# A change to a kernel

A Trainium2 kernel in Tile. Each change is traced through the code before it is run; then its result is given, and at the end why.

## The inputs

From the reference program:

~~~python
D_MODEL = 2048
BATCH = 1
SEQ = 256
DEPTH = 1
HEAD_DIM = 64
Q_BLOCK = 128
RMS_EPS = 1e-6
MASK_VALUE = -1e30
ALIBI_MAX_EXP = 8.0
FOX_HEADS = 7
NSA_HEADS = 8
NSA_KV_GROUPS = 2
NSA_CMP_LEN = 32
NSA_CMP_STRIDE = 16
NSA_SEL_BLOCK = 64
NSA_TOP_N = 16
NSA_WINDOW = 512
NSA_FORCE_SCORE = 1e4
DIL_CONFIGS = ((128, 1), (512, 4), (2048, 16))
DIL_HEADS_PER_GROUP = 3
DIL_HEADS = DIL_HEADS_PER_GROUP * len(DIL_CONFIGS)
DIFF_HEADS = 4
DIFF_QK_DIM = 64
DIFF_V_DIM = 2 * DIFF_QK_DIM
MIX_WIDTH = (FOX_HEADS + NSA_HEADS + DIL_HEADS) * HEAD_DIM + DIFF_HEADS * DIFF_V_DIM
D_FF = ((8 * D_MODEL + 3 * 256 - 1) // (3 * 256)) * 256
NSA_KV = NSA_KV_GROUPS * HEAD_DIM
N_IN = sum(w for _, w in IN_SPLITS)
CHUNK = 64
N_MEM = 256
NORM_EPS = 1e-6
NEG_INF = -1e30
A_HEADS = 8
A_HEAD_DIM = 128
A_WIDTH = A_HEADS * A_HEAD_DIM
A_LEFT_CHUNKS = 8
A_BAND = (A_LEFT_CHUNKS + 1) * CHUNK
REL_CLIP = 128
B_HEADS = 16
B_HEAD_DIM = 64
B_WIDTH = B_HEADS * B_HEAD_DIM
DECAY_LORA = 64
def setup_inputs(seed=0):
    out = dict(first_inputs(seed))
    for name, value in second_inputs(seed + 1).items():
        if name != "x":
            out[name + "_2"] = value
    return out
def setup_inputs(seed=0):
    import zlib
    import numpy as np
    out = dict(_drawn_inputs(seed))
    spreads = {}
    factors = {'norm_mix_g': 8.0,
     'norm_ffn_g': 7.757,
     'fox_f_bias': 3.138,
     'nsa_cmp_pos': 6.67,
     'diff_lambda': 3.861,
     'diff_subln_g': 8.0,
     'a_q_g_2': 8.0,
     'a_k_g_2': 8.0,
     'b_mu_w_2': 64.0,
     'b_k_k_2': 64.0,
     'b_k_a_2': 11.862,
     'b_ln_b_2': 22.434,
     'mem_norm_g_2': 8.0,
     'c_q_g_2': 8.0,
     'c_k_g_2': 8.0,
     'a_rel_bias_2': 8.0,
     'b_w2_2': 5.679,
     'b_ln_w_2': 4.788}
    for name, (base, spread) in spreads.items():
        noise = np.random.default_rng([zlib.crc32(name.encode()), seed]).standard_normal(out[name].shape)
        drawn = base * np.exp(spread * noise) if base else spread * noise
        out[name] = jnp.asarray(drawn.astype(out[name].dtype))
    for name, factor in factors.items():
        out[name] = (out[name] * factor).astype(out[name].dtype)
    return out
~~~

## The kernel

This version passes the check below. Parts that the changes do not touch are left out, as marked.

~~~python
import heapq
from collections import deque
from contextlib import ExitStack
import numpy as np
import concourse.bass as bass
import concourse.tile as tile
from concourse import mybir
from concourse._compat import with_exitstack
F32 = mybir.dt.float32
F32R = mybir.dt.float32r
AF = mybir.ActivationFunctionType
OP = mybir.AluOpType
AX = mybir.AxisListType
PSUM = bass.MemoryType.PSUM
D = 2048
S = 256
NT = D // 128
N_IN = 5919
D_FF = 5632
N2 = 16512
NEG = -1e30
EM05 = float(np.exp(-0.5))
FOX_Q, FOX_K, FOX_V = 0, 448, 896
NSA_Q, CMP_K, CMP_V, SLC_K, SLC_V, WIN_K, WIN_V = 1351, 1863, 1991, 2119, 2247, 2375, 2503
DIL_Q, DIL_K, DIL_V = 2655, 3231, 3807
DIF_Q, DIF_K, DIF_V = 4383, 4895, 5407
def shape_constants():
# ... lines 28 to 31 left out
    def table(slope, ok):
        return np.where(ok, -np.float32(slope) * dist, np.float32(NEG)).astype(np.float32)
    def slopes(n):
        return (2.0 ** (-8.0 * np.arange(1, n + 1) / n)).astype(np.float32)
    tabs = [table(0.0, causal)]
    tabs += [table(s, causal) for s in slopes(8)]
    for h, s in enumerate(slopes(9)):
        win, dil = ((128, 1), (512, 4), (2048, 16))[h // 3]
        tabs.append(table(s, causal & (dist % dil == 0) & (dist <= win)))
    tabs += [table(s, causal) for s in slopes(4)]
    tabs = np.stack(tabs)
# ... lines 43 to 45 left out
    cons["ident"] = np.eye(128)
    cons["ones"] = np.ones((128, 128))
    cons["bones"] = (c64[:, None] == c64[None, :])
    cons["anti"] = np.eye(128)[::-1]
    same = c64[:, None] == c64[None, :]
# ... lines 51 to 56 left out
    for b in (16, 32):
        lm.append((s64[:, None] // (2 * b) == t64[None, :] // (2 * b))
                  & (s64[:, None] // b % 2 == 0) & (t64[None, :] // b % 2 == 1))
    cons["lmask"] = np.concatenate(lm, 1)
    cons["qeye"] = np.tile(np.eye(16).reshape(1, 256), (128, 1))
# ... lines 62 to 65 left out
    cons["vmask"] = (i[:, None] // 16 == np.arange(8)[None, :])
    ctab = np.full((128, 2, 8, 16), NEG)
    cm = np.zeros((128, 2, 16))
    for qt in range(2):
        tq = qt * 128 + np.arange(128)
        dc = (tq[:, None] - (np.arange(15) * 16 + 31)[None, :]).astype(np.float32)
        for h, s in enumerate(slopes(8)):
            ctab[:, qt, h, :15] = np.where(dc >= 0, -s * dc, NEG)
        cm[:, qt, :15] = dc >= 0
    cons["ctab"] = ctab.reshape(128, 256)
    cons["cmask"] = cm.reshape(128, 32)
    out, off = [], {}
    for phase in PHASES:
        cols, parts = 0, []
        for k in phase:
            v = np.asarray(cons[k], np.float32)
            off[k] = (cols, v.shape[1])
            cols += v.shape[1]
            parts.append(v)
        out.append(np.ascontiguousarray(np.concatenate(parts, 1), np.float32))
    return tabs, out, off
PHASES = (("ident", "ones", "bones", "anti"),
          ("trif", "vmask", "ctab", "cmask"),
          ("sel7",),
          ("tri", "gmask", "lmask"),
          ("qeye",))
TABS, CONST, COFF = shape_constants()
BUFS = {"q": 12, "dt": 6, "e": 8, "pt": 4, "tab": 3, "b2": 3, "tq": 1}
SLOTS = 52
WB = {"W": 3, "Wh": 3, "Wl": 3}
AT = {"fox": 8, "nsa": 10, "dil": 8, "diff": 4, "pre": 4, "solve": 20, "a": 5, "c": 2}
ADA_START = ((0, 4), (1, 5), (2, 6), (3, 7))
ADA_FIRST = 4
XS_AT = 2
EARLY = [[(FOX_Q, 128), (FOX_Q + 128, 128)], [(FOX_K, 128), (FOX_K + 128, 128)],
         [(FOX_Q + 256, 128), (FOX_K + 256, 128)],
         [(FOX_Q + 384, 64), (DIL_Q + 512, 64), (FOX_K + 384, 64), (DIL_K + 512, 64)],
         [(CMP_K, 128), (CMP_V, 128)],
         [(NSA_Q, 64), (NSA_Q + 256, 64), (NSA_Q + 64, 64), (NSA_Q + 320, 64)],
         [(NSA_Q + 128, 64), (NSA_Q + 384, 64), (NSA_Q + 192, 64), (NSA_Q + 448, 64)],
         [(SLC_K, 128), (WIN_K, 128)],
         [(DIL_Q, 128), (DIL_Q + 128, 128)], [(DIL_K, 128), (DIL_K + 128, 128)],
         [(DIL_Q + 256, 128), (DIL_Q + 384, 128)], [(DIL_K + 256, 128), (DIL_K + 384, 128)]]
AHEAD = (0, 4, 2, 0)
ADA_RATE = 1.4
RATES = (0.5, 0.8, 0.8, 0.8, 1.0)
SUMMED = (14, 14)
NARROW = {"start"}
HEADS = (0, 1, 2, 3, 4, 5, 7, 11, 8, 12, 9, 13, 10, 14, 15, 18, 16, 19, 17, 20, 21, 22, 6, 23)
ROWS = {"w_out": np.concatenate([np.arange(64 * h, 64 * h + 64) for h in HEADS] + [np.arange(1536, 2048)])}
class Tiles:
    def __init__(self, n, make):
        self.n, self.make, self.made = n, make, {}
    def __len__(self):
        return self.n
    def __getitem__(self, k):
        if k not in self.made:
            self.made[k] = self.make(k)
        return self.made[k]
class Build:
    def __init__(self, ctx, tc, I, out):
        self.tc, self.nc, self.I, self.out = tc, tc.nc, I, out
        P = lambda name, bufs, **k: ctx.enter_context(tc.tile_pool(name=name, bufs=bufs, **k))
# ... lines 129 to 133 left out
        self.pd = P("pdense", 4, space=PSUM)
        self.pp = P("pside", 4, space=PSUM)
        self.dp = P("dram", 1, space=bass.MemoryType.DRAM)
        self.todo, self.seq = [], 0
        self.bg, self.credit, self.rate, self.chunks = deque(), 0.0, 0.0, 0
        self.C = {}
        self.packed = {w: [[], 0] for w in WEIGHTS}
        self.at = 0
        self.active = []
        self.parts = {}
        self.sq = {}
        self.turn = 0
    def slot(self, shape=(128, 512), dt=F32):
        return self.sp.tile(list(shape), dt, name="s", tag="s")
    def tmp(self, shape=(128, 256), tag="q"):
        return self.tp.tile(list(shape), F32, name=tag, tag=tag, bufs=BUFS[tag])
    def pin(self, ins):
        self.tc.keep_in_program_order(ins)
    def tiny(self, n, p=128):
        t = self.yp.tile([128, 32], F32, name="y", tag="y")
        return t[:p, :n]
    def ps(self, name="ps"):
        return self.pp.tile([128, 512], F32, name="ps", tag="p")
    def mm(self, out, lhsT, rhs, start=True, stop=True):
        self.nc.tensor.matmul(out, lhsT, rhs, start=start, stop=stop)
    def tr(self, out, in_, p0=0):
        n = in_.shape[0]
        self.nc.tensor.transpose(out, in_, self.ident[p0:p0 + n, p0:p0 + n])
    def load(self, dst, src):
        self.pin(self.nc.sync.dma_start(dst, src))
    def rsqrt(self, out, x, t):
        v = self.nc.vector
        self.nc.scalar.activation(out, x, AF.Abs_reciprocal_sqrt)
        v.scalar_tensor_tensor(t, out, -0.5, out, op0=OP.mult, op1=OP.mult)
        v.tensor_tensor(t, t, x, op=OP.mult)
        v.scalar_tensor_tensor(out, t, 1.5, out, op0=OP.add, op1=OP.mult)
    def split(self, out, src):
        self.nc.scalar.copy(out[:, :256], src)
        self.nc.vector.tensor_tensor(out[:, 256:], src, out[:, :256], op=OP.subtract)
    def split_scaled(self, src, g):
        x = self.slot(dt=F32R)
        self.nc.scalar.activation(x[:, :256], src, AF.Copy, scale=g)
        self.nc.vector.scalar_tensor_tensor(x[:, 256:], src, g, x[:, :256], op0=OP.mult, op1=OP.subtract)
        return x
    def total(self, ps):
        if self.narrow:
            return ps[:, :256]
        t = self.tmp(tag="dt")
        self.nc.scalar.copy(t, ps[:, 256:512])
        self.nc.vector.tensor_tensor(t, ps[:, :256], t, op=OP.add)
        return t
    def comb(self, ps, out, scale=1.0):
        nc = self.nc
        if self.narrow:
            nc.scalar.activation(out, ps[:, :256], AF.Copy, scale=scale)
        elif scale == 1.0:
            t = self.tmp(tag="dt")
            nc.scalar.copy(t, ps[:, 256:512])
            nc.vector.tensor_tensor(out, ps[:, :256], t, op=OP.add)
        else:
            t = self.tmp(tag="dt")
            nc.scalar.activation(t, ps[:, 256:512], AF.Copy, scale=scale)
            nc.vector.scalar_tensor_tensor(out, ps[:, :256], scale, t, op0=OP.mult, op1=OP.add)
    def later(self, n, fn):
        self.seq += 1
        heapq.heappush(self.todo, (self.at + n, self.seq, fn))
    def begin(self, fn):
        self.active.append(fn())
        self.advance(self.active[-1])
    def advance(self, task):
        if next(task, self) is self:
            self.active.remove(task)
    def step(self):
        self.at += 1
        for task in list(self.active):
            self.advance(task)
        while self.todo and self.todo[0][0] <= self.at:
            self.begin(heapq.heappop(self.todo)[2])
    def drain(self):
        while self.todo or self.active:
            self.step()
    def wait(self, ready):
        while not ready():
            yield
    def trickle(self, rate):
        self.credit += rate
        while self.credit >= 1 and self.bg:
            self.credit -= 1
            self.bg.popleft()()
        if not self.bg:
            self.credit = 0
    def settle(self, n):
        while self.chunks < n:
            self.bg.popleft()()
    def piece(self, w, row0, segs, k0, nk, ncols):
        nc = self.nc
        W = self.wp.tile([128, 1024], F32, name="W", bufs=WB["W"])
        Wh = self.wp.tile([128, 1024], F32R, name="Wh", bufs=WB["Wh"])
        Wl = self.wp.tile([128, 1024], F32R, name="Wl", bufs=WB["Wl"])
        nc.sync.dma_start(W[:, :nk * ncols], self.pack(w, row0 + k0 * 128, nk, segs))
        n = nk * ncols
        nc.scalar.copy(Wh[:, :n], W[:, :n])
        nc.vector.tensor_tensor(Wl[:, :n], W[:, :n], Wh[:, :n], op=OP.subtract)
        r = lambda t: t[:, :n].rearrange("p (k c) -> p k c", k=nk)
        return r(Wh), r(Wl)
    def whole(self, w, row0, segs, k0, nk, ncols):
        name = ("W", "Wh", "Wl")[self.turn % 3]
        self.turn += 1
        W = self.wp.tile([128, 1024], F32, name=name, bufs=WB[name])
        self.nc.sync.dma_start(W[:, :nk * ncols], self.pack(w, row0 + k0 * 128, nk, segs))
        return W[:, :nk * ncols].rearrange("p (k c) -> p k c", k=nk)
    def unit_b(self, X, w, segs, evacs, row0=0, full=False):
        nb = len(evacs)
        K = len(X)
        first, part = self.parts.pop((w, tuple(segs)), (0, None))
        if part is not None:
            evacs = [self.add_part(part[:, b * 256:b * 256 + 256], evacs[b]) for b in range(nb)]
        ps = [self.pd.tile([128, 512], F32, name="pd", tag="pd") for _ in range(nb)]
        kp = 1024 // (128 * nb)
        for k0 in range(first, K, kp):
            nk = min(kp, K - k0)
            if full:
                W = self.whole(w, row0, segs, k0, nk, 128 * nb)
            else:
                Wh, Wl = self.piece(w, row0, segs, k0, nk, 128 * nb)
            tiles = [(b, k0 + j, slice(b * 128, b * 128 + 128), j) for b in range(nb) for j in range(nk)]
            for b, k, c, j in tiles:
                if full:
                    self.mm(ps[b][:, :256], W[:, j, c], X[k], k == 0, k == K - 1)
                elif self.narrow:
                    self.mm(ps[b][:, :256], Wh[:, j, c], X[k][:, :256], k == first, False)
                    self.mm(ps[b][:, :256], Wh[:, j, c], X[k][:, 256:], False, False)
                else:
                    self.mm(ps[b], Wh[:, j, c], X[k], k == first, False)
            for b, k, c, j in () if full else tiles:
                self.mm(ps[b][:, :256], Wl[:, j, c], X[k][:, :256], False, k == K - 1)
            if k0 + nk == K:
                for b in range(nb):
                    evacs[b](ps[b])
            self.trickle(self.rate)
            self.step()
    def ahead(self, X, w, segs):
        part = self.slot()
        copy = lambda b: lambda ps: self.nc.scalar.copy(part[:, b * 256:b * 256 + 256], ps[:, :256])
        self.unit_b(X, w, segs, [copy(0), copy(1)])
        self.parts[w, tuple(segs)] = len(X), part
    def add_part(self, part, evac):
        def f(ps):
            self.nc.vector.tensor_tensor(ps[:, :256], ps[:, :256], part, op=OP.add)
            evac(ps)
        return f
    def unit_a(self, X, w, segs, n, evac, full=False):
        K = len(X)
        ps = [self.pd.tile([128, 512], F32, name="pd", tag="pd") for _ in range(2)]
        kp = 1024 // n
        for k0 in range(0, K, kp):
            nk = min(kp, K - k0)
            if full:
                W = self.whole(w, 0, segs, k0, nk, n)
# ... lines 293 to 308 left out
    def pack(self, w, row0, nk, segs, flip=False):
        cols = sum(n for _, n in segs)
        off = self.packed[w][1]
        self.packed[w][0].append((row0, nk, tuple(segs), flip))
        self.packed[w][1] += 128 * nk * cols
        return self.I[w][off:off + 128 * nk * cols].rearrange("(p c) -> p c", p=128)
    def setup(self):
        nc, I = self.nc, self.I
        con = self.cp.tile([128, CONST[0].shape[1]], F32, name="con")
        nc.sync.dma_start(con, I["const0"])
        self.C.update({k: con[:, o:o + n] for k, (o, n) in COFF.items() if k in PHASES[0]})
        self.ident = self.C["ident"]
        self.ones = self.C["ones"]
    def consts(self, n):
        w = CONST[n].shape[1]
        for a in range(0, w, 512):
            t = self.slot()
            b = min(a + 512, w)
            self.load(t[:, :b - a], self.I[f"const{n}"][:, a:b])
            for k in PHASES[n]:
                o, c = COFF[k]
                if a <= o < b:
                    self.C[k] = t[:, o - a:o - a + c]
    def ada_setup(self):
# ... lines 333 to 335 left out
        nc.scalar.activation(t, c, AF.Tanh, scale=0.5)
        nc.vector.scalar_tensor_tensor(t, t, 1.0, c, op0=OP.add, op1=OP.mult)
        self.cact = self.cp.tile([128, 16], F32, name="cact")
        nc.vector.tensor_scalar(self.cact, t, 0.5, None, op0=OP.mult)
        self.mod = self.cp.tile([128, 96], F32, name="mod")
        crow = self.tmp((128, 2, 1024), tag="tq")
        self.crow = [crow[:, a] for a in range(2)]
        for a in range(4):
# ... lines 344 to 347 left out
            p = self.ps()
            self.mm(p, self.ones, d)
            nc.scalar.copy(self.crow[a // 2][:, a % 2 * 512:a % 2 * 512 + 512], p)
    def ada_queue(self, chunks):
        for group in chunks:
            st = {n: {} for n in group}
            for k in range(8):
                for n in group:
                    self.bg.append(lambda n=n, k=k, st=st: self.ada_piece(n, k, st[n]))
    def ada_done(self, n, p):
        self.nc.vector.tensor_tensor(self.mod[:, 4 * n:4 * n + 4], p, self.adab[:, 4 * n:4 * n + 4], op=OP.add)
        self.chunks += 1
    def ada_piece(self, n, k, st):
# ... lines 361 to 364 left out
        W = self.tmp((128, 1024), tag="b2")
        self.load(W, self.pack("ada_w", half * 1024, 8, [(f * 128, 128)], True))
        nc.vector.scalar_tensor_tensor(W, W, 1.0, self.crow[half], op0=OP.mult, op1=OP.mult, accum_out=acc[:, k:k + 1])
        if k == 7:
            a = acc.rearrange("p (f x) -> p f x", x=2)
# ... lines 370 to 372 left out
    def load_feat(self, src):
        ts = []
        for j in range(8):
            t = self.slot()
            self.load(t, src[j])
            ts.append(t)
        return ts
    def feat_rstd(self, ts):
        nc, v = self.nc, self.nc.vector
        acc = None
# ... lines 383 to 397 left out
    def column(self, r, name):
        p = self.ps()
        o = self.cp.tile([128, 2], F32, name=name)
        for t in range(2):
            self.mm(p[:, t:t + 1], r[0:1, t * 128:t * 128 + 128], self.ones[0:1, 0:1])
        self.nc.vector.tensor_copy(o, p[:, :2])
        return o
    def start(self):
        self.narrow = "start" in NARROW
        nc, I = self.nc, self.I
        self.setup()
        w = PARW
        cols = self.cp.tile([128, w], F32, name="cols")
# ... lines 411 to 413 left out
        self.V = o = {}
        at = 192
# ... lines 416 to 424 left out
        def scaled(k):
            x = half(pairs, k)
            nc.scalar.activation(x, half(mem, k), AF.Copy, scale=par[:, 80 + k:81 + k])
            return x
        X = Tiles(NT, scaled)
# ... lines 430 to 432 left out
        v.tensor_scalar(o["aqg"], o["aqg"], 128.0 ** -0.5, None, op0=OP.mult)
        v.tensor_scalar(o["cqg"], o["cqg"], 1.0 / 16.0, None, op0=OP.mult)
        v.tensor_scalar(o["subln"], o["subln"], 1.0 - 0.2, None, op0=OP.mult)
        self.ka1 = self.cp.tile([128, 8], F32, name="ka1")
        v.tensor_scalar(self.ka1, o["ka"], -1.0, 1.0, op0=OP.mult, op1=OP.add)
        self.mk_d = self.dp.tile([8, 128, 256], F32, name="mk_d")
        self.mv_d = self.dp.tile([2, 128, 1024], F32, name="mv_d")
# ... lines 440 to 463 left out
        def mv_evac(n):
            def f(t, ps):
                y = self.slot()
                nc.scalar.activation(y, ps, AF.Copy, scale=rm[:, t:t + 1])
                nc.gpsimd.dma_start(self.mv_d[t][:, n * 512:(n + 1) * 512], y)
            return f
# ... lines 470 to 479 left out
        A = self.tiny(16)
# ... lines 481 to 497 left out
    def scores(self, heads):
        nc, v = self.nc, self.nc.vector
        ps = [self.ps() for _ in heads]
        for lo, hi, q0 in ((0, 256, 128), (256, 384, 0)):
# ... lines 502 to 508 left out
        for p, (_, _, tab, _) in zip(ps, heads):
# ... lines 510 to 521 left out
        return out
    def weigh(self, e, f):
        for a, (lo, hi) in enumerate(((0, 256), (256, 384))):
            self.nc.scalar.activation(e[:, lo:hi], e[:, lo:hi], AF.Copy, scale=f[:, a:a + 1])
    def pt(self, e):
        p = self.ps()
        self.tr(p[:, 0:128], e[:, 256:384])
        self.tr(p[:, 128:256], e[:, 0:128])
        self.tr(p[:, 256:384], e[:, 128:256])
        t = self.tmp((128, 384), tag="pt")
        self.nc.scalar.copy(t, p[:, :384])
        return t
    def pv(self, heads, start=True, stop=True):
        for o, v0, v1, t in heads:
            self.mm(o, v0, t[:, 0:256], start, False)
        for o, v0, v1, t in heads:
            self.mm(o[:, 128:256], v1, t[:, 256:384], False, stop)
    def halves(self, p, heads):
        return [p[64 * a:64 * a + 64, :256] for a in range(len(heads))]
    def table(self, n):
        t = self.tmp((128, 256), tag="tab")
        self.load(t, self.I["tabs"][n])
        return t
    def put(self, t, ps, rows=slice(0, 128)):
        if self.O[t] is None:
            self.O[t] = self.slot(dt=F32R)
        o = self.O[t][rows]
        self.nc.scalar.copy(o[:, :256], ps[rows, :256])
        self.nc.vector.tensor_tensor(o[:, 256:], ps[rows, :256], o[:, :256], op=OP.subtract)
    def recip(self, s):
        r = self.tiny(s.shape[1])
        self.nc.vector.reciprocal(r, s)
        return r
    def fox_heads(self, hs):
        tab = self.table(0)
        yield from self.wait(lambda: self.ncum is not None)
        es = []
        for e, m, sm in self.scores([(self.hq[h], self.hk[h], tab, (self.sel7[h], self.ncum[h % 2])) for h in hs]):
# ... lines 560 to 562 left out
        ts = [self.pt(e) for e in es]
# ... lines 564 to 566 left out
        self.pv([(o, fv(0, h), fv(1, h), t) for o, h, t in zip(self.halves(p, hs), hs, ts)])
# ... lines 568 to 609 left out
    def nsa_gates(self):
        nc = self.nc
        g = self.cp.tile([128, 48], F32, name="gates")
        for t in range(2):
            nc.scalar.activation(g[:, 24 * t:24 * t + 24], self.nv[t][:, 256:280], AF.Tanh, scale=0.5)
        nc.vector.tensor_scalar(g, g, 0.5, 0.5, op0=OP.mult, op1=OP.add)
        self.gate = g.rearrange("p (t h b) -> p t h b", t=2, b=3)
    def nsa_compress(self):
        nc, v, I = self.nc, self.nc.vector, self.I
# ... lines 619 to 622 left out
        for kv in range(2):
            w1 = self.tmp((128, 1024), tag="b2") if kv else self.wp.tile([128, 1024], F32, name="W", bufs=WB["W"])
# ... lines 625 to 652 left out
        nc.scalar.activation(y, y, AF.Tanh, scale=float(np.sqrt(2.0 / np.pi)))
# ... lines 654 to 691 left out
        sm = self.tiny(16)
        v.tensor_reduce(sm, e3, axis=AX.X, op=OP.add)
# ... lines 694 to 707 left out
    def nsa_heads(self, j):
# ... lines 709 to 712 left out
        es = []
# ... lines 714 to 723 left out
        ts = [[self.pt(e) for e in pair] for pair in es]
        yield from self.wait(lambda: self.pct is not None)
        yield
        p = self.ps()
# ... lines 728 to 734 left out
    def dil_triples(self, run, pairs):
        nc, v = self.nc, self.nc.vector
        M = {i: self.tiny(6) for i in run}
        Z = {i: self.tiny(6) for i in run}
        es = {}
# ... lines 740 to 777 left out
    def diff_lam(self):
# ... lines 779 to 788 left out
        self.nlam = self.cp.tile([128, 1], F32, name="nlam")
# ... lines 790 to 793 left out
        tab = self.table(18 + h)
        es, fs = [], []
        yield
        rows = (slice(0, 64), slice(64, 128))
        for e, _, sm in self.scores([(self.fq[h][s], self.fk[h][s], tab, None) for s in rows]):
# ... lines 799 to 802 left out
        for a, (lo, hi) in enumerate(((0, 256), (256, 384))):
# ... lines 804 to 824 left out
    def mixer(self):
        self.narrow = "mixer" in NARROW
        I, X = self.I, self.X
# ... lines 828 to 835 left out
        slots = {}
        def dest(kind, scale):
            s = slots.get(kind)
            if s is None or s[1] == 2:
                s = slots[kind] = [self.slot(), 0]
            d = s[0][:, s[1] * 256:s[1] * 256 + 256]
            s[1] += 1
            return d, (lambda ps: self.comb(ps, d, scale))
        def block(segs, kind, scale=1.0):
            d, ev = dest(kind, scale)
            return d, ev, segs
        def pair(b0, b1):
            self.unit_b(X, w, b0[2] + b1[2], [b0[1], b1[1]])
            return b0[0], b1[0]
# ... lines 850 to 860 left out
        def keep(dst, n):
            def f(t, ps):
                dst[t] = self.slot()
                self.nc.scalar.copy(dst[t][:, :n], ps)
            return f
# ... lines 866 to 920 left out
    def residual(self, f, g, ss=None, gain=None):
        nc = self.nc
        def ev(ps):
            h = self.h[f]
            nc.vector.scalar_tensor_tensor(h, self.total(ps), g[:, f:f + 1], h, op0=OP.mult, op1=OP.add)
            if ss is None:
                return
            self.square_sum(ss, 0, f, h, 1.0)
            if gain is not None:
                self.square_sum(ss, 1, f, h, gain[:, f:f + 1])
                self.X.append(self.split_scaled(h, self.gg[:, f:f + 1]))
        return ev
    def square_sum(self, ss, i, f, h, scale):
        nc, sq = self.nc, self.sq
# ... lines 935 to 951 left out
    def turned(self, src, dst, k, scale=None):
# ... lines 953 to 968 left out
    def ffn(self):
        self.narrow = "ffn" in NARROW
        nc, I = self.nc, self.I
# ... lines 972 to 975 left out
        A = self.tiny(16)
        nc.vector.scalar_tensor_tensor(A, self.mod[:, 64:80], 1.0, self.par[:, 32:48], op0=OP.add, op1=OP.mult)
        X = []
# ... lines 979 to 987 left out
        for hh in range(2):
            G = []
# ... lines 990 to 994 left out
                def gate(b):
                    def f(ps):
                        nc.scalar.activation(gs[b], self.total(ps), AF.Silu)
                    return f
                def up(b):
                    def f(ps):
                        t = self.tmp()
                        nc.vector.tensor_tensor(t, self.total(ps), gs[b], op=OP.mult)
                        x = self.slot(dt=F32R)
                        self.split(x, t)
                        G.append(x)
                    return f
# ... lines 1007 to 1019 left out
    def final_norm(self):
# ... lines 1021 to 1035 left out
        self.xd = self.dp.tile([8, 128, 512], F32, name="xd")
        def x2_part(j):
            t = self.tmp((128, 1024), tag="b2")[:, :512]
            for a in range(2):
                k = 2 * j + a
                v.scalar_tensor_tensor(t[:, a * 256:a * 256 + 256], self.h[k], par[:, 48 + k:49 + k], r1,
                                       op0=OP.mult, op1=OP.mult)
            nc.gpsimd.dma_start(self.xd[j], t)
            yield
        for j in range(8):
            self.later(2 + 2 * j, lambda j=j: x2_part(j))
    def comb_r(self, ps, out, scale=1.0):
        x = self.total(ps)
        if scale == 1.0:
            self.nc.vector.tensor_tensor(out, x, self.rt, op=OP.mult)
        else:
            self.nc.vector.scalar_tensor_tensor(out, x, scale, self.rt, op0=OP.mult, op1=OP.mult)
    def silu_half(self, z):
        t = self.tmp()
        self.nc.scalar.activation(t, z, AF.Tanh)
        self.nc.vector.scalar_tensor_tensor(z, t, 1.0, z, op0=OP.add, op1=OP.mult)
    def rw_lora(self):
        nc, v, I = self.nc, self.nc.vector, self.I
        w = "w_in_2"
        wa = self.slot()
        def ev(ps):
            self.pin(v.memset(wa[:, 0:1], 0.0))
            self.comb_r(ps, wa[:, 1:257])
# ... lines 1064 to 1091 left out
    def rw_lerp(self, raw, i, which):
        v = self.nc.vector
        d = self.tmp()
        v.tensor_tensor(d, raw[:, 0:256], raw[:, 1:257], op=OP.subtract)
        o = self.tmp() if which < 2 else self.rw[i]["vb"][:, :256]
        v.scalar_tensor_tensor(o, d, self.V["mu"][:, which * 8 + i:which * 8 + i + 1], raw[:, 1:257],
                               op0=OP.mult, op1=OP.add)
        return o
    def rw_pre(self, i, raw):
        nc, v = self.nc, self.nc.vector
        V = self.V
# ... lines 1103 to 1117 left out
        nc.scalar.activation(Pi, p, AF.Exp, scale=-1.0)
# ... lines 1119 to 1123 left out
        nc.scalar.activation(a, p, AF.Tanh, scale=0.5, bias=V["a0"][:, i:i + 1])
        v.tensor_scalar(a, a, 0.5, 0.5, op0=OP.mult, op1=OP.add)
        q = self.tmp()
        nc.scalar.activation(q, k, AF.Square, scale=V["kk"][:, i:i + 1])
# ... lines 1128 to 1155 left out
        for c in range(4):
            for h in range(2):
                s = slice(64 * h, 64 * h + 64)
                self.mm(pg[h][:, c * 128:c * 128 + 128], bk[s, c].rearrange("p x t -> p (x t)"),
                        ar[s, c].rearrange("p x t -> p (x t)"))
        for h in range(2):
            s = slice(64 * h, 64 * h + 64)
            v.tensor_tensor(gm[h], pg[h].rearrange("p (c t) -> p c t", c=4),
                            self.C["gmask"][:, None, :].to_broadcast([128, 4, 128]), op=OP.mult)
# ... lines 1165 to 1167 left out
        for c in range(4):
            self.tr(p[:, c * 128:c * 128 + 128], bk[:, c].rearrange("p x t -> p (x t)"))
        st["bkt"] = self.slot((128, 4, 128))
        nc.scalar.copy(st["bkt"], p.rearrange("p (c t) -> p c t", c=4))
    def rw_solve(self, g):
        nc, v = self.nc, self.nc.vector
        B = self.tmp((128, 16, 16))
# ... lines 1175 to 1179 left out
        Q = self.tmp((128, 16, 16))
# ... lines 1181 to 1186 left out
        T = self.tmp((128, 16, 16))
# ... lines 1188 to 1192 left out
        for h in range(2):
            for b in range(4):
                s = slice(h * 64 + b * 16, h * 64 + b * 16 + 16)
                for x in range(2):
                    dst = tq[s, :, :, x, b * 16:b * 16 + 16].rearrange("p j c t -> p (j c) t")
# ... lines 1198 to 1200 left out
    def rw_merge(self, i):
# ... lines 1202 to 1205 left out
        ro = [half(), half()]
        hs = (slice(0, 64), slice(64, 128))
        for h, s in enumerate(hs):
            for m in range(2):
                v.tensor_tensor(ro[m][s], st["gm"][h][s, :, 0:64],
# ... lines 1211 to 1234 left out
    def rw_scan(self, g, c):
        nc, v = self.nc, self.nc.vector
        R = [self.rw[4 * g + j] for j in range(4)]
        hs = [slice(0, 64), slice(64, 128)]
        if c == 0:
            self.rwo = [self.slot((128, 2, 256)) for _ in range(2)]
            for j in range(4):
                R[j]["o"] = self.rwo[j // 2][:, j % 2, :]
        ST, O = self.rwst, self.rwo
        cs = slice(c * 64, c * 64 + 64)
        half = lambda: self.tmp((128, 384), tag="e")[:, :256].rearrange("p (c t) -> p c t", c=4)
        uv = [half(), half()]
# ... lines 1247 to 1307 left out
    def rw_post(self, i):
# ... lines 1309 to 1314 left out
        q = self.tmp()
        nc.scalar.activation(q, o, AF.Square)
        yield
        p = self.ps()[:, :256]
# ... lines 1319 to 1321 left out
        r = self.tmp()
        self.rsqrt(r, x, q)
        v.tensor_tensor(o, o, r, op=OP.mult)
        nc.scalar.activation(o, o, AF.Identity, scale=self.V["lnw"][:, i:i + 1], bias=self.V["lnb"][:, i:i + 1])
        v.tensor_tensor(o, o, st["bv"], op=OP.add)
        st["y"] = o
    def rwkv(self):
        nc, I = self.nc, self.I
        w = "w_in_2"
        self.rw = {}
        self.rd = self.dp.tile([2, 2, 4, 4, 64, 64], F32, name="rd")
        self.qd = self.dp.tile([2, 2, 128, 16, 16], F32, name="qd")
# ... lines 1334 to 1337 left out
        def raw_evac(i, which):
            def f(ps):
                s = self.tmp((128, 257), tag="e")
                self.pin(nc.vector.memset(s[:, 0:1], 0.0))
                self.comb_r(ps, s[:, 1:257])
                raws[i, which] = s
            return f
        def group(g):
            for i in range(4 * g, 4 * g + 4, 2):
                for which in range(3):
                    self.unit_b(self.X, w, [(4096 + which * 1024 + i * 128, 256)],
                                [raw_evac(i, which), raw_evac(i + 1, which)])
                for a in range(2):
                    self.later(AT["pre"] * a, lambda i=i + a: self.rw_pre(i, [raws.pop((i, j)) for j in range(3)]))
            self.later(AT["pre"] * 2, lambda: chain(g))
        def chain(g):
            four = range(4 * g, 4 * g + 4)
            yield from self.wait(lambda: all("bkt" in self.rw.get(i, ()) for i in four))
            self.rw_solve(g)
            for _ in range(AT["solve"]):
                yield
            run = []
            for i in four:
                run.append(self.rw_merge(i))
                yield from together(run, 2)
            yield from together(run, 1)
            for c in range(4):
                yield from self.rw_scan(g, c)
            run = []
            for i in four:
                run.append(self.rw_post(i))
                yield from together(run, 2)
            yield from together(run, 1)
        def together(run, n):
            while len(run) >= n:
                for r in list(run):
                    if next(r, self) is self:
                        run.remove(r)
                yield
        self.rw_group = group
        def z_evac(i):
            def f(ps):
                z = self.tmp()
                self.comb_r(ps, z, 0.5)
                self.silu_half(z)
                st = self.rw[i]
                nc.vector.tensor_tensor(z, z, st["y"], op=OP.mult)
                self.yb[i] = self.slot(dt=F32R)
                self.split(self.yb[i], z)
            return f
        self.bz = lambda i: self.unit_b(self.X, w, [(7168 + i * 128, 256)],
                                        [z_evac(i), z_evac(i + 1)])
    def a_bias(self):
        nc, v = self.nc, self.nc.vector
        rb = self.slot()
        self.load(rb[:8, :257], self.I["a_rel_bias_2"][0])
        p = self.ps()
        for a in range(2):
            self.tr(p[:, 8 * a:8 * a + 8], rb[:8, 128 * a:128 * a + 128])
        t = self.tiny(16)
        v.tensor_copy(t, p[:, :16])
# ... lines 1399 to 1402 left out
        v.tensor_copy(f[:8, 0:128], rb[:8, 256:257].to_broadcast([8, 128]))
        v.tensor_copy(f[:8, 128:384], p[:8, 0:256])
        self.fd = self.dp.tile([128, 8, 383], F32, name="fd")
        row = self.dp.tile([8, 383], F32, name="row")
        nc.gpsimd.dma_start(row, f[:8, :383])
        nc.gpsimd.dma_start(self.fd, row[None].to_broadcast([128, 8, 383]))
    def qk_norm(self, groups, gains, width):
        nc, v = self.nc, self.nc.vector
        qs = []
        for ys in groups:
            for y in ys:
                q = self.tmp()
                nc.scalar.activation(q, y, AF.Square)
                qs.append(q)
        yield
        for ys, gs in zip(groups, gains):
            p = self.ps()[:, :256]
            for a, y in enumerate(ys):
                q = qs.pop(0)
                self.mm(p, self.ones, q, a == 0, a == len(ys) - 1)
            x = self.tmp()
            v.tensor_scalar(x, p, 1.0 / width, 1e-6, op0=OP.mult, op1=OP.add)
            r = self.tmp()
            self.rsqrt(r, x, q)
            for y, g in zip(ys, gs):
                v.scalar_tensor_tensor(y, y, g, r, op0=OP.mult, op1=OP.mult)
        yield
    def a_head(self, h, q, k):
        nc, v = self.nc, self.nc.vector
        yield from self.qk_norm([[q], [k]], [[self.V["aqg"]], [self.V["akg"]]], 128)
        tr = self.tmp(tag="tab")
        self.load(tr, bass.AP(tensor=self.fd.tensor, offset=self.fd.offset + h * 383 + 127,
                              ap=[[8 * 383 - 1, 128], [1, 256]]))
        v.memset(tr[0:64, 192:256], NEG)
        p = self.ps()
        self.mm(p[:, 0:256], q[:, 128:256], k)
        self.mm(p[:, 256:384], q[:, 0:128], k[:, 0:128])
        e = self.tmp((128, 384), tag="e")
        m = self.tiny(2)
        sm = self.tiny(2)
        for a, (lo, hi, t0) in enumerate(((0, 256, 0), (256, 384, 128))):
            v.tensor_tensor_reduce(e[:, lo:hi], p[:, lo:hi], tr[:, t0:256], scale=1.0, scalar=-3e38,
                                   op0=OP.add, op1=OP.max, accum_out=m[:, a:a + 1])
        v.tensor_scalar(m, m, -1.0, None, op0=OP.mult)
        for a, (lo, hi) in enumerate(((0, 256), (256, 384))):
            nc.scalar.activation(e[:, lo:hi], e[:, lo:hi], AF.Exp, bias=m[:, a:a + 1], accum_out=sm[:, a:a + 1])
        self.weigh(e, self.recip(sm))
        yield
        t = self.pt(e)
        yield
        p = self.ps()[:, :256]
        c = slice(128 * (h % 4), 128 * (h % 4) + 128)
        self.pv([(p, self.av[h // 4][0][:, c], self.av[h // 4][1][:, c], t)])
        nc.vector.tensor_copy(q, p)
        self.yao[h] = q
    def c_head(self, h, q):
        nc, v = self.nc, self.nc.vector
        yield from self.qk_norm([q], [[self.V["cqg"][:, a:a + 1] for a in range(2)]], 256)
        mk = self.slot((128, 2, 256))
        self.load(mk, self.mk_d[2 * h:2 * h + 2].rearrange("a p m -> p a m"))
        mv = self.slot((128, 2, 256))
        self.load(mv, self.mv_d[:, :, 256 * h:256 * h + 256].rearrange("t p c -> p t c"))
        p = self.ps()
        e = self.slot((128, 2, 256))
        m = self.tiny(2)
        sm = self.tiny(2)
        for t in range(2):
            for a in range(2):
                self.mm(p[:, t * 256:t * 256 + 256], q[a][:, t * 128:t * 128 + 128], mk[:, a, :], a == 0, a == 1)
        v.tensor_reduce(m, p.rearrange("p (t c) -> p t c", t=2), axis=AX.X, op=OP.max)
        v.tensor_scalar(m, m, -1.0, None, op0=OP.mult)
        for t in range(2):
            nc.scalar.activation(e[:, t], p[:, t * 256:t * 256 + 256], AF.Exp, bias=m[:, t:t + 1],
                                 accum_out=sm[:, t:t + 1])
        r = self.recip(sm)
        for t in range(2):
            v.tensor_scalar(e[:, t], e[:, t], r[:, t:t + 1], None, op0=OP.mult)
        yield
        p = self.ps().rearrange("p (m q) -> p m q", m=2)
        for mt in range(2):
            for t in range(2):
                self.tr(p[:, mt, t * 128:t * 128 + 128], e[:, t, mt * 128:mt * 128 + 128])
        pt = self.slot((128, 2, 256))
        nc.scalar.copy(pt, p)
        yield
        p = self.ps().rearrange("p (a q) -> p a q", a=2)
        for a in range(2):
            for mt in range(2):
                self.mm(p[:, a], mv[:, mt, a * 128:a * 128 + 128], pt[:, mt], mt == 0, mt == 1)
        for a in range(2):
            v.tensor_copy(q[a], p[:, a])
            self.yco[2 * h + a] = q[a]
    def second(self):
        self.narrow = "second" in NARROW
        nc, v, I = self.nc, self.nc.vector, self.I
        w = "w_in_2"
        self.final_norm()
        self.consts(3)
        self.consts(4)
        self.rwkv()
        self.rw_group(0)
        self.a_bias()
        self.av = [[None, None], [None, None]]
        def av_evac(n):
            def f(t, ps):
                self.av[n][t] = self.slot()
                v.tensor_scalar(self.av[n][t], ps, self.rcol[:, t:t + 1], None, op0=OP.mult)
            return f
        for n in range(2):
            self.unit_a(self.X, w, [(2048 + n * 512, 512)], 512, av_evac(n))
        self.yao = [None] * 8
        for h in range(0, 8, 2):
            s = [self.slot(), self.slot()]
            ev = lambda x: [lambda ps, a=a: self.comb_r(ps, s[x][:, a * 256:a * 256 + 256]) for a in range(2)]
            self.unit_b(self.X, w, [(h * 128, 256)], ev(0))
            self.unit_b(self.X, w, [(1024 + h * 128, 256)], ev(1))
            for a in range(2):
                c = slice(a * 256, a * 256 + 256)
                self.later(AT["a"] * a, lambda h=h + a, s=s, c=c: self.a_head(h, s[0][:, c], s[1][:, c]))
        self.rw_group(1)
        self.yco = [None] * 8
        for h in range(4):
            s = self.slot()
            ev = [lambda ps, a=a, s=s: self.comb_r(ps, s[:, a * 256:a * 256 + 256]) for a in range(2)]
            self.unit_b(self.X, w, [(8320 + h * 256, 256)], ev)
            self.later(AT["c"], lambda h=h, s=s: self.c_head(h, [s[:, :256], s[:, 256:]]))
        self.ya, self.yc = [None] * 8, [None] * 8
        def z_evac(src, dst, i):
            def f(ps):
                z = self.tmp()
                self.comb_r(ps, z, 0.5)
                self.silu_half(z)
                v.tensor_tensor(z, z, src[i], op=OP.mult)
                dst[i] = self.slot(dt=F32R)
                self.split(dst[i], z)
            return f
        for base, src, dst in ((3072, self.yao, self.ya), (9344, self.yco, self.yc), (0, 0, 0)):
            if not base:
                self.drain()
            for i in range(0, 8, 2):
                if not base:
                    self.bz(i)
                    continue
                self.unit_b(self.X, w, [(base + i * 128, 256)],
                            [z_evac(src, dst, i), z_evac(src, dst, i + 1)])
        self.narrow = "gates" in NARROW
# ... lines 1549 to 1552 left out
        M = [None] * 16
        for n in range(4):
            m = sums[:, n % 2]
            for x, (base, y, wu) in enumerate(ups):
                gs = self.tmp((128, 1024), tag="b2")
                def gate(t, ps, gs=gs):
                    nc.scalar.activation(gs[:, t * 512:t * 512 + 512], ps, AF.Tanh, scale=half[:, t:t + 1])
                def up(t, ps, gs=gs, m=m, x=x):
                    a = slice(t * 512, t * 512 + 512)
                    d = gs[:, a] if x else m[:, a]
                    v.scalar_tensor_tensor(d, gs[:, a], 1.0, ps, op0=OP.add, op1=OP.mult)
                    if x:
                        v.tensor_tensor(m[:, a], m[:, a], d, op=OP.add)
                self.unit_a(self.X, w, [(base + n * 512, 512)], 512, gate)
                self.unit_a(y, wu, [(n * 512, 512)], 512, up)
            self.later(1, lambda m=m, n=n: self.turned(m, M, 4 * n, 0.5))
        def out_evac(k):
            def f(ps):
                x = xs[k // 2][:, k % 2 * 256:k % 2 * 256 + 256]
                v.tensor_tensor(x, self.total(ps), x, op=OP.add)
                nc.sync.dma_start(self.out[k * 128:k * 128 + 128], x)
            return f
# ... lines 1575 to 1578 left out
def tile_hybrid_two_blocks(ctx, tc, ins, out):
    b = Build(ctx, tc, ins, out)
    b.start()
    b.mixer()
    b.ffn()
    b.second()
    return b.packed
WEIGHTS = ("ada_w", "w_in", "w_out", "ffn_w_gate", "ffn_w_up", "ffn_w_down", "w_mem_kv_2", "w_in_2",
           "w_up_a_2", "w_up_b_2", "w_up_c_2", "w_o_2")
PARAMS = (("mu", 24), ("a0", 8), ("kk", 8), ("ka", 8), ("rk", 8), ("lnw", 8), ("lnb", 8), ("aqg", 1), ("akg", 1),
          ("cqg", 2), ("ckg", 2), ("subln", 1), ("pos", 32), ("muwa", 1))
SMALL = ("fox_f_bias", "nsa_cmp_w1", "nsa_cmp_w2", "diff_lambda", "b_w2_2", "b_w0_2", "b_a2_2", "a_rel_bias_2")
PARW = 192 + sum(n for _, n in PARAMS)
COLUMNS = ("c", "norm_mix_g", "norm_ffn_g", "final_norm_g", "norm_g_2", "mem_norm_g_2", "ada_b",
           "b_mu_rkv_2", "b_a0_2", "b_k_k_2", "b_k_a_2", "b_r_k_2", "b_ln_w_2", "b_ln_b_2", "a_q_g_2", "a_k_g_2",
           "c_q_g_2", "c_k_g_2", "diff_subln_g", "nsa_cmp_pos", ("b_mu_w_2", "b_mu_a_2"))
def lay_columns(inputs):
    out = []
    for k in COLUMNS:
        v = np.concatenate([inputs[n].reshape(-1) for n in k]) if isinstance(k, tuple) else inputs[k].reshape(-1)
        out.append(v.reshape(-1, 128).T)
    return np.concatenate(out, 1)
def lay_features(x):
    return x[0].T.reshape(8, 2, 128, 256).transpose(0, 2, 1, 3).reshape(8, 128, 512)
def lay_blocks(w, specs, rows=None):
    w = w.reshape(-1, w.shape[-1])
    if rows is not None:
        w = w[rows]
    out = []
    for row0, nk, segs, flip in specs:
        b = np.concatenate([w[row0:row0 + nk * 128, c:c + n] for c, n in segs], 1)
        out.append((b.T if flip else b.reshape(nk, 128, -1).transpose(1, 0, 2)).reshape(-1))
    return np.concatenate(out)
def kernel(**inputs):
    import concourse.bacc as _bacc
    import concourse.tile as _tile
    from concourse import mybir as _mybir
    from concourse.bass_utils import run_bass_kernel_spmd as _run
    nc = _bacc.Bacc("TRN2", target_bir_lowering=False, num_devices=1)
    inputs = {k: np.asarray(v) for k, v in inputs.items()}
    laid = {"cols": lay_columns(inputs), "xt": lay_features(inputs["x"]), "memt": lay_features(inputs["mem_2"]),
            "tabs": TABS}
    laid.update({f"const{n}": c for n, c in enumerate(CONST)})
    laid.update({k: inputs[k] for k in SMALL})
    shapes = {k: v.shape for k, v in laid.items()}
    shapes.update({k: (inputs[k].size,) for k in WEIGHTS})
    shapes["w_in"] = (D * (N_IN + 1),)
    aps = {k: nc.dram_tensor(f"in_{k}_dram", s, _mybir.dt.float32, kind="ExternalInput").ap()
           for k, s in shapes.items()}
    out = nc.dram_tensor("out_0_dram", (2048, 256), _mybir.dt.float32, kind="ExternalOutput").ap()
# ... lines 1629 to 1636 left out
~~~

## The check

Each version is built for the chip and then run in the instruction-level simulator with its race detector on. The run must end, and the outputs must be finite and agree with the reference within bounds. A version can fail by a data race, a semaphore race, a deadlock, NaN or inf, wrong values, a read of memory that it has not written, or a refusal by the build. The simulator fills memory that was never written with NaN and refuses most reads of bytes that still belong to an earlier tile. Tile gives a tile its slot at its first write; tiles of one tag take their slots in the order in which the code first writes them, while other ready work may be reordered; a deadlock over slots is found when the kernel is built.

## Change 1, to the kernel above

~~~diff
--- before.py
+++ after.py
@@ -93,7 +93,7 @@
 BUFS = {"q": 12, "dt": 6, "e": 8, "pt": 4, "tab": 3, "b2": 3, "tq": 1}
 SLOTS = 52
 WB = {"W": 3, "Wh": 3, "Wl": 3}
-AT = {"fox": 8, "nsa": 10, "dil": 8, "diff": 4, "pre": 4, "solve": 20, "a": 5, "c": 2}
+AT = {"fox": 8, "nsa": 10, "dil": 8, "diff": 4, "pre": 4, "solve": 20, "c": 2}
 ADA_START = ((0, 4), (1, 5), (2, 6), (3, 7))
 ADA_FIRST = 4
 XS_AT = 2
@@ -1427,34 +1427,58 @@
             for y, g in zip(ys, gs):
                 v.scalar_tensor_tensor(y, y, g, r, op0=OP.mult, op1=OP.mult)
         yield
-    def a_head(self, h, q, k):
+    def a_pair(self, h, qs, ks):
         nc, v = self.nc, self.nc.vector
-        yield from self.qk_norm([[q], [k]], [[self.V["aqg"]], [self.V["akg"]]], 128)
-        tr = self.tmp(tag="tab")
-        self.load(tr, bass.AP(tensor=self.fd.tensor, offset=self.fd.offset + h * 383 + 127,
-                              ap=[[8 * 383 - 1, 128], [1, 256]]))
-        v.memset(tr[0:64, 192:256], NEG)
+        sq = []
+        for y in (qs, ks):
+            sq.append(self.slot())
+            nc.scalar.activation(sq[-1], y, AF.Square)
+        yield
+        for y, q2, g in zip((qs, ks), sq, (self.V["aqg"], self.V["akg"])):
+            p = self.ps()
+            self.mm(p, self.ones, q2)
+            x = self.slot()
+            v.tensor_scalar(x, p, 1.0 / 128, 1e-6, op0=OP.mult, op1=OP.add)
+            r = self.slot()
+            self.rsqrt(r, x, q2)
+            v.scalar_tensor_tensor(y, y, g, r, op0=OP.mult, op1=OP.mult)
+        yield
+        yield
+        halves = [slice(256 * a, 256 * a + 256) for a in range(2)]
+        q, k = [qs[:, c] for c in halves], [ks[:, c] for c in halves]
+        es = []
+        for a in range(2):
+            tr = self.tmp(tag="tab")
+            self.load(tr, bass.AP(tensor=self.fd.tensor, offset=self.fd.offset + (h + a) * 383 + 127,
+                                  ap=[[8 * 383 - 1, 128], [1, 256]]))
+            v.memset(tr[0:64, 192:256], NEG)
+            p = self.ps()
+            self.mm(p[:, 0:256], q[a][:, 128:256], k[a])
+            self.mm(p[:, 256:384], q[a][:, 0:128], k[a][:, 0:128])
+            e = self.tmp((128, 384), tag="e")
+            m = self.tiny(2)
+            sm = self.tiny(2)
+            for b, (lo, hi, t0) in enumerate(((0, 256, 0), (256, 384, 128))):
+                v.tensor_tensor_reduce(e[:, lo:hi], p[:, lo:hi], tr[:, t0:256], scale=1.0, scalar=-3e38,
+                                       op0=OP.add, op1=OP.max, accum_out=m[:, b:b + 1])
+            v.tensor_scalar(m, m, -1.0, None, op0=OP.mult)
+            for b, (lo, hi) in enumerate(((0, 256), (256, 384))):
+                nc.scalar.activation(e[:, lo:hi], e[:, lo:hi], AF.Exp, bias=m[:, b:b + 1],
+                                     accum_out=sm[:, b:b + 1])
+            self.weigh(e, self.recip(sm))
+            es.append(e)
+        yield
+        yield
+        ts = [self.pt(e) for e in es]
+        yield
         p = self.ps()
-        self.mm(p[:, 0:256], q[:, 128:256], k)
-        self.mm(p[:, 256:384], q[:, 0:128], k[:, 0:128])
-        e = self.tmp((128, 384), tag="e")
-        m = self.tiny(2)
-        sm = self.tiny(2)
-        for a, (lo, hi, t0) in enumerate(((0, 256, 0), (256, 384, 128))):
-            v.tensor_tensor_reduce(e[:, lo:hi], p[:, lo:hi], tr[:, t0:256], scale=1.0, scalar=-3e38,
-                                   op0=OP.add, op1=OP.max, accum_out=m[:, a:a + 1])
-        v.tensor_scalar(m, m, -1.0, None, op0=OP.mult)
-        for a, (lo, hi) in enumerate(((0, 256), (256, 384))):
-            nc.scalar.activation(e[:, lo:hi], e[:, lo:hi], AF.Exp, bias=m[:, a:a + 1], accum_out=sm[:, a:a + 1])
-        self.weigh(e, self.recip(sm))
-        yield
-        t = self.pt(e)
-        yield
-        p = self.ps()[:, :256]
-        c = slice(128 * (h % 4), 128 * (h % 4) + 128)
-        self.pv([(p, self.av[h // 4][0][:, c], self.av[h // 4][1][:, c], t)])
-        nc.vector.tensor_copy(q, p)
-        self.yao[h] = q
+        for a in range(2):
+            c = slice(128 * ((h + a) % 4), 128 * ((h + a) % 4) + 128)
+            av = self.av[h // 4]
+            self.pv([(p[:, halves[a]], av[0][:, c], av[1][:, c], ts[a])])
+        v.tensor_copy(qs, p)
+        for a in range(2):
+            self.yao[h + a] = q[a]
     def c_head(self, h, q):
         nc, v = self.nc, self.nc.vector
         yield from self.qk_norm([q], [[self.V["cqg"][:, a:a + 1] for a in range(2)]], 256)
@@ -1516,9 +1540,7 @@
             ev = lambda x: [lambda ps, a=a: self.comb_r(ps, s[x][:, a * 256:a * 256 + 256]) for a in range(2)]
             self.unit_b(self.X, w, [(h * 128, 256)], ev(0))
             self.unit_b(self.X, w, [(1024 + h * 128, 256)], ev(1))
-            for a in range(2):
-                c = slice(a * 256, a * 256 + 256)
-                self.later(AT["a"] * a, lambda h=h + a, s=s, c=c: self.a_head(h, s[0][:, c], s[1][:, c]))
+            self.later(1, lambda h=h, s=s: self.a_pair(h, s[0], s[1]))
         self.rw_group(1)
         self.yco = [None] * 8
         for h in range(4):
~~~

### Trace

1. Hunks in order.
 - `AT` loses its `"a": 5` entry.
 - `a_head` becomes `a_pair(h, qs, ks)`. Squares, `x` and `r` move from `tmp()` (tag q, 256 wide) to `slot()` (tag s, 512 wide). Two `tab` tiles, two `e` tiles and two `pt` tiles are used per pair. Both heads' outputs share one `ps()` bank, and one 512-wide copy goes into `qs`.
 - In `second`, two `later` calls per pair become one `later(1, ...)` with the whole slots `s[0]`, `s[1]`.

2. Names. Does anything still read `AT["a"]` or `a_head`? Among printed lines the only users were the removed loop in `second` and its callee. Other readers include `AT["pre"]`, `AT["solve"]` and `AT["c"]`, all kept. The lambda binds `h=h, s=s`, so a later iteration cannot rebind them. `halves` inside `a_pair` is a local list and does not touch the method `self.halves`.

3. First reads of `qs` and `ks`. `ev(0)` writes `s[0][:, 0:256]` and `s[0][:, 256:512]` through `comb_r`; `ev(1)` does the same for `s[1]`. Both `unit_b` calls run their evacs at `k0 + nk == K` (k0 = 12), before `later` is called. `activation(sq[-1], y, AF.Square)` reads all 512 columns, all written.

4. Norm. `self.mm(p, self.ones, q2)` has K=128, M=128, N=512: exactly one 2 KiB bank. A 128x128 matrix of ones sums over partitions per column, so columns 0-255 give head h's sum and 256-511 head h+1's, each over 128 features. `1.0 / 128` matches the old `width`. `rsqrt(r, x, q2)` overwrites `q2` as scratch after the matmul read it; that is a tracked write after read on the same tile. The gain is `[128,1]` and the same for every head, so widening is right. `v.tensor_scalar(x, p, ...)` has one PSUM input and an SBUF output, which is legal. Values are unchanged.

5. Scores, h=6, a=1: `q[1][:, 128:256]` is the stationary 128x128 operand and `k[1]` the 256-column moving one, giving `p[:, 0:256]`; the second matmul fills 256:384. Table offset is 7*383+127, the same formula as head 7 before. Partition step 8*383-1 = 3063, columns 0..255. The last element is 2808 + 127*3063 + 255 = 392064, and `fd` holds 128*8*383 = 392192, so the access stays inside. `t0` 0 and 128 match the widths 256 and 128. `b` replaces the old loop name `a`, and `m[:, b:b+1]`, `sm[:, b:b+1]` follow it, so the outer `a` is not clobbered.

6. Output bank. Does head h+1's `start=True` spoil head h's sum? Sequence for p:
 - a=0: start on columns 0:256, then a non-start matmul on 128:256, which ends that head.
 - a=1: start on 256:512, then a non-start matmul on 384:512.
 The Trainium skill's PSUM page says a start clears written bits over the whole bank but leaves data. Head h is finished by then, so its data remains, and head h+1's second matmul finds bits set by its own first. Could the scheduler place a=1's start between a=0's two matmuls? All four write one PSUM tile, and same-bank TensorE pairs keep queue order. `c_head` has the identical shape: `p[:, a]` with `mt == 0`, `mt == 1` for two column halves of one bank. The order is therefore held by the tile's own bank tracking.

7. `v.tensor_copy(qs, p)` reads 512 columns, all written. It overwrites `qs` after both score matmuls read it, in program order and tracked. `ts` already exists and `ks` is dead. `yao[h+a] = q[a]` are views into that tile.

8. Slots of tag s. Steps: with T the step at which the pair's units end, squares fall at T+1, norm at T+2, an empty advance at T+3, scores at T+4, an empty one at T+5, `pt` at T+6, `pv` at T+7. At T+2 the extra live slots are two squares plus one `x` and one `r`: four. The next pair's `s[0]` is first written just before T+4 (three of its four steps later), when the extras are dead. So the pair's worst is qs, ks + 4 = 6, with `av` 4 and earlier `yao` at most 3: at most 13 above the shared base (X and rwkv state among it). Is there a heavier moment already in the passing code? At the end of the z loops, `ya` 8 and `yc` 8 are live, plus X and group 0's two `rwo` slots, with chain(1) at a similar offset (about 48 steps after its group; pair 6 sits at about 50 after group 0). That is at least as heavy. Near the merges (about offset 30) the first pair adds `av` 4 + 6 = 10, against `ya` about 6-7, `yao` 1-2, `yco` 4 and two `rwo` in the z phase. The full total of 52 cannot be formed, since `rw_pre`, `rw_merge`, `rw_scan` and `rw_lora` are partly left out.

9. Tag e, 8 buffers. Each pair holds two from T+4 to T+6. For pair 6, group(1)'s first two raws are taken just before T+4: 2 + 2 = 4 plus what chain(0) holds (printed: `uv` 2, or `ro` 2 for each of two merges: at most 4). That makes 8 at worst, which fits. Before T+8 two more raws come, with `es` gone. The old code had 4 raws plus head 7's `e` near T+7 to T+8, that is 5, and all six raws by T+12 in both versions. The pinned memsets in `raw_evac` therefore meet no heavier load on the printed lines.

10. Tags `tab` (3) and `pt` (4). The `tab` tiles of pair 2 are its 3rd and 4th; the 4th needs the 1st back, whose readers are pair 0's, eight steps earlier in program order. The load is pinned, but it waits only on earlier work, so no cycle forms. Two `pt` per pair with eight steps between pairs fit 4.

11. `pp`, 4 banks. `ts` takes two banks, each evacuated by its own scalar copy; scores take two, drained by the reduces. No task holds a bank across a yield here. The `tiny` tiles m, sm and the reciprocal of head h die before head h+1's are written.

12. Consumers. `z_evac` for `yao` runs after group(1) (24 steps) and four c units (16 steps), while the last pair finishes at T+7, so `src[i]` is set.

13. Weighing. No certain fault was found. The riskiest new access is the shared output bank of `pv`, closed by head h's group ending before the second `start`. The remaining risk is a slot deadlock in tag s or e, whose totals rest partly on unseen lines; the heavier z phase suggests room. The forecast is that the version will pass.

Verdict before the run: it passes the check (chance of passing: 86 in 100).

### Result

The version deadlocked.

~~~text
DeadlockException: Deadlock detected!
Tile s_14706 (needed by I-14707, InstActivation from kernel.py::166) is waiting for a slot of tag 's' (without tag= or offset=, a tile's tag is its name) of pool 'slots' (bufs=52); all of that tag's slots are held by s_11951, s_11960, s_12097, s_12108, s_12245, s_12256, s_12393, s_12404, s_12541, s_12552, s_12689, s_12700, s_12837, s_12852, s_12991, s_13004, s_13009, s_13029, s_13031, s_13090, s_13115, s_13120, s_13125, s_13481, s_13568, s_13616, s_13617, s_13632, s_13673, s_13724, s_13760, s_13761, s_13815, s_13956, s_14031, s_14063, s_14064, s_14079, s_14114, s_14161, s_14193, s_14194, s_142 [cut]
Tile tab_15272 (needed by I-15273, InstDMACopy from kernel.py::163) is waiting for a slot of tag 'tab' (without tag= or offset=, a tile's tag is its name) of pool 'temps' (bufs=3); all of that tag's slots are held by tab_14786, tab_14804, tab_15254.
Tile dt_15444 (needed by I-15445, InstTensorCopy from kernel.py::182) is waiting for a slot of tag 'dt' (without tag= or offset=, a tile's tag is its name) of pool 'temps' (bufs=6); all of that tag's slots are held by dt_14766, dt_14770, dt_15010, dt_15014, dt_15224, dt_15228.
Tile pd_15744 (needed by I-15752, InstMatmult from kernel.py::158) is waiting for a slot of tag 'pd' (without tag= or offset=, a tile's tag is its name) of pool 'pdense' (bufs=4); all of that tag's slots are held by pd_15290, pd_15291, pd_15465, pd_15466.
Tile Wh_15912 (needed by I-15915, InstTensorCopy from kernel.py::235) is waiting for a slot of tag 'Wh' (without tag= or offset=, a tile's tag is its name) of pool 'wts' (bufs=3); all of that tag's slots are held by Wh_15747, Wh_15790, Wh_15835.
Tile W_16072 (needed by I-16075, InstDMACopy from kernel.py::233) is waiting for a slot of tag 'W' (without tag= or offset=, a tile's tag is its name) of pool 'wts' (bufs=3); all of that tag's slots are held by W_15911, W_15964, W_16001.
[cut]
~~~

## Trying a fix

`s_14706` is written by the first activation in `rsqrt`, so it is an `r` of `a_pair`. It precedes the first pair's `tab_14786` and `tab_14804`, and finds all 52 slots held (the holder list is cut). At the first norm, tag s carries four `av` tiles, `qs`, `ks`, two squares and `x`; `r` is the tenth. The old head kept norm scratch in tag q. Its highest pair load there was eight: `av` plus two pairs' `s`. Likely group 0's state and `self.X` fill the rest. The change's four `slot()` scratch tiles set this off; the other waits likely follow. The repair must remove the scratch from tag s at full width. `b2` already holds 1024 columns, but has three buffers, so squaring must also follow each operand's norm.

~~~diff
--- before.py
+++ after.py
@@ -1430,18 +1430,15 @@
     def a_pair(self, h, qs, ks):
         nc, v = self.nc, self.nc.vector
-        sq = []
-        for y in (qs, ks):
-            sq.append(self.slot())
-            nc.scalar.activation(sq[-1], y, AF.Square)
-        yield
-        for y, q2, g in zip((qs, ks), sq, (self.V["aqg"], self.V["akg"])):
+        for y, g in zip((qs, ks), (self.V["aqg"], self.V["akg"])):
+            q2 = self.tmp((128, 1024), tag="b2")[:, :512]
+            nc.scalar.activation(q2, y, AF.Square)
+            yield
             p = self.ps()
             self.mm(p, self.ones, q2)
-            x = self.slot()
+            x = self.tmp((128, 1024), tag="b2")[:, :512]
             v.tensor_scalar(x, p, 1.0 / 128, 1e-6, op0=OP.mult, op1=OP.add)
-            r = self.slot()
+            r = self.tmp((128, 1024), tag="b2")[:, :512]
             self.rsqrt(r, x, q2)
             v.scalar_tensor_tensor(y, y, g, r, op0=OP.mult, op1=OP.mult)
-        yield
         yield
         halves = [slice(256 * a, 256 * a + 256) for a in range(2)]
~~~

The pair now takes only `qs` and `ks` from tag s, and `ks` dies at T+4, earlier than before the change, so that load should not exceed the passing version's. `b2` needs three buffers at once, exactly its count; only one square crosses a yield, and no printed task of `second` holds `b2` then. No pool grows. Left: an unseen `b2` user, or tag e, where two score tiles meet the merges' unseen tiles. A pass is likely. Chance of passing: 85 in 100.

The patched version passed the check.

The run confirms that freeing tag `s` of the norm scratch cures the deadlock; it was not run on a chip. It gives up the squaring of `ks` ahead of `qs`'s norm, and the empty step between the `ks` norm and the scores. "must remove the scratch" is too strong: whether moving fewer tiles suffices went untested. "squaring must also follow each operand's norm" misstates it: only `ks`'s square follows `qs`'s norm. "the first pair's" is an inference. "`av` plus two pairs' `s`" is a miscount: in the old code the second head read `ks` at T+7, before the next pair's `s[1]` was first written, just before T+8, so `av` with the first two pairs' `s` came to seven; eight came with the third pair's `qs`, with earlier `yao` sources kept. Which tiles held the other slots when `r` waited rests on left-out lines and a cut list. Tag `q` held this scratch before the change.

## Why change 1 failed

The deciding rule comes from the check's statement: tiles of a tag take their slots at first write, in the order in which the code writes them, and a deadlock over slots is found at the build. So demand at a point of the code has to fit the fixed count, unless other ready work can be reordered ahead to free a slot. Before the change, `qk_norm` drew all its scratch from `self.tmp()` in tag `q`, so the norm added nothing to tag `s`.

On a chip. The build stops while the instructions are being ordered, so no program exists and nothing reaches a chip.

The trace in hindsight. Step 8 went wrong. It saw the right tag and its "four" is the right live peak of the scratch, reached at the first `r`. It then compared with the z loops: "That is at least as heavy." That was assumed: no total was formed, and much of the rwkv state is left out. The nearer comparison was the same place in the passing code, where the norm took none from tag `s`. The diff showed the risk: `self.tmp()` replaced by `self.slot()` in a pool set to `SLOTS = 52`, where X, `av`, `yao` sources and rwkv state live long.

Step 13 then let "suggests room" decide. Step 9 counted tag `e` at 8 of 8 and called it fitting; the patched version keeps the paired score tiles and passed, so that place was not the fault. The scores stay at T+4 there, with the `ks` norm moved to T+3.

To carry over. When a change adds tiles to a tag, count all tiles of that tag that are live at once at that point of the code, long-lived ones included, against its fixed slots, and do not call it safe by likeness to another phase.
